# A change to a kernel

A Trainium2 kernel in Tile. Each change is traced through the code before it is run; then its result is given, and at the end why.

## The inputs

From the reference program:

~~~python
D_MODEL = 1024
BATCH = 1
SEQ = 512
DEPTH = 1
D_CONV = D_MODEL // 2
CONV_WIDTH = 31
M_INNER = D_MODEL // 2
M_HEADS = 4
M_HEAD_DIM = M_INNER // M_HEADS
QK_CONV_WIDTH = 4
CHUNK = 64
N_GROUPS = 4
E_PER_GROUP = 8
N_EXPERTS = N_GROUPS * E_PER_GROUP
TOP_K = 2
D_EXPERT = D_MODEL // 2
EXPERT_ROWS = 128
RMS_EPS = 1e-6
LN_EPS = 1e-5
IN_WIDTHS = (D_CONV, D_CONV, M_INNER, M_INNER, M_INNER, M_INNER, M_HEADS, M_HEADS, D_MODEL, D_MODEL)
D_IN = 2 * D_CONV + 4 * M_INNER + 2 * M_HEADS + 2 * D_MODEL
DEPTH_2 = 2
N_A_LAYERS = DEPTH_2 // 2
N_B_LAYERS = DEPTH_2 - N_A_LAYERS
A_HEADS = 8
A_DK = 128
A_DV = 128
A_CONV = 4
A_CHUNK = 64
A_QK = A_HEADS * A_DK
A_V = A_HEADS * A_DV
A_IN = 2 * A_QK + 2 * A_V + 2 * A_HEADS
B_HEADS = 16
B_KV_HEADS = 4
B_GROUP = B_HEADS // B_KV_HEADS
B_DH = 64
B_WINDOW = 128
B_BLOCK = 128
FFN_DIM = 2816
FFN_CONV = 3
EPS = 1e-6
_drawn_inputs = setup_inputs
def setup_inputs(seed=0):
    out = dict(first_inputs(seed))
    for name, value in second_inputs(seed + 1).items():
        if name != "x":
            out[name + "_2"] = value
    return out
def setup_inputs(seed=0):
    import zlib
    import numpy as np
    out = dict(_drawn_inputs(seed))
    spreads = {}
    factors = {'g_norm1': 6.671,
     'conv_dw_b': 5.256,
     'conv_ln_g': 8.0,
     'conv_ln_b': 6.669,
     'qk_conv_b': 7.338,
     'm_norm_g': 8.0,
     'g_norm2': 3.239,
     'b_rg': 8.0,
     'b_re': 8.0,
     'kv_norm_2': 3.631,
     'kv_b_2': 3.668,
     'b_norm_2': 6.147,
     'b_b_q_2': 8.0,
     'b_b_o_2': 9.834,
     'f_conv_b_2': 2.992,
     'b_sinks_2': 7.7}
    for name, (base, spread) in spreads.items():
        noise = np.random.default_rng([zlib.crc32(name.encode()), seed]).standard_normal(out[name].shape)
        drawn = base * np.exp(spread * noise) if base else spread * noise
        out[name] = __import__('jax').numpy.asarray(drawn.astype(out[name].dtype))
    for name, factor in factors.items():
        out[name] = (out[name] * factor).astype(out[name].dtype)
    return out
~~~

## The kernel

This version passes the check below. Parts that the changes do not touch are left out, as marked.

~~~python
from contextlib import ExitStack
import numpy as np
import concourse.bass as bass
import concourse.tile as tile
from concourse import mybir
from concourse.masks import make_identity
F32 = mybir.dt.float32
F32R = mybir.dt.float32r
I32 = mybir.dt.int32
U8 = mybir.dt.uint8
ACTF = mybir.ActivationFunctionType
ALU = mybir.AluOpType
AX = mybir.AxisListType
PSUM = bass.MemoryType.PSUM
DRAM = bass.MemoryType.DRAM
T = 512
NT = 4
D = 1024
KD = 8
EPS = 1e-6
class Net:
    def __init__(self, ctx, tc, a):
        self.ctx, self.tc, self.nc, self.a = ctx, tc, tc.nc, a
        self.pools = {}
        self.n = 0
    def pool(self, name, bufs=1, space=None, ctx=None):
        kw = {} if space is None else {"space": space}
        p = (ctx or self.ctx).enter_context(self.tc.tile_pool(name=name, bufs=bufs, **kw))
        self.pools[name] = p
        return p
    def tl(self, pool, tag, shape, dt=F32, bufs=None):
        self.n += 1
        kw = {} if bufs is None else {"bufs": bufs}
        return self.pools[pool].tile(shape, dt, tag=tag, name=f"{tag}_{self.n}", **kw)
    def act(self, dt=F32, shape=(128, T)):
        return self.tl("act", "act", list(shape), dt)
    def small(self, shape, dt=F32, tag="small"):
        n = 1
        for x in shape[1:]:
            n *= x
        if n >= 64:
            return self.act(dt, shape)
        return self.tl("small", f"{tag}{shape[1:]}{dt}", list(shape), dt)
    def const(self, name, shape, dt=F32):
        return self.pools["cst"].tile(list(shape), dt, name=name, tag=name)
    def setup(self, raw=5, w=3, res=10):
        nc = self.nc
        self.pool("cst", 1)
        self.pool("small", 8)
        self.pool("res", res)
        self.pool("w", w)
        self.pool("raw", raw)
        self.pool("dram", 1, DRAM)
        self.ident = self.const("ident", [128, 128])
        make_identity(nc, self.ident)
        self.ones = self.const("ones", [128, 1])
        nc.gpsimd.memset(self.ones, 1.0)
        self.pick = self.const("pick", [40, 8], F32R)
        z = self.small([40, 8])
        nc.vector.memset(z, 0.0)
        nc.vector.tensor_copy(out=z[0:8], in_=self.ident[0:8, 0:8])
        nc.vector.tensor_copy(out=z[32:40], in_=self.ident[32:40, 32:40])
        nc.scalar.copy(out=self.pick, in_=z)
    def res(self):
        return self.tl("res", "res", [128, T])
    def mm_ps(self):
        return self.tl("ps", "mm", [128, T], F32, bufs=3)
    def wk_ps(self):
        return self.tl("ps", "wk", [128, T], F32, bufs=self.n_wk)
    def raw(self, src, n):
        t = self.tl("raw", "raw", [128, 2048])
        self.nc.sync.dma_start(out=t[:, :n], in_=src)
        return t
    def split_w(self, src, n):
        hi = self.tl("w", "whi", [128, 1024], F32R)
        lo = self.tl("w", "wlo", [128, 1024], F32R)
        self.split(hi[:, :n], lo[:, :n], src)
        return hi, lo
    def split(self, hi, lo, src):
        self.nc.scalar.copy(out=hi, in_=src)
        self.nc.vector.tensor_tensor(out=lo, in0=src, in1=hi.bitcast(F32), op=ALU.subtract)
    def split_act(self, src, scale=None):
        hi, lo = self.act(F32R), self.act(F32R)
        if scale is None:
            self.split(hi, lo, src)
        else:
            self.nc.scalar.activation(out=hi, in_=src, func=ACTF.Copy, scale=scale)
            self.nc.vector.scalar_tensor_tensor(
                out=lo, in0=src, scalar=scale, in1=hi.bitcast(F32), op0=ALU.mult, op1=ALU.subtract)
        return hi, lo
    def dense(self, p, w, x, first=True, last=True, off=0):
        wh, wl = w
        n = len(x)
        mm = self.nc.tensor.matmul
        for k, (xh, xl) in enumerate(x):
            s = slice(off + k * 128, off + (k + 1) * 128)
            mm(out=p, lhsT=wh[:, s], rhs=xh, start=first and k == 0, stop=False)
            mm(out=p, lhsT=wh[:, s], rhs=xl, start=False, stop=False)
            mm(out=p, lhsT=wl[:, s], rhs=xh, start=False, stop=last and k == n - 1)
    def rsqrt_cols(self, x, n, scale, eps):
        y = self.small([128, n], tag="rsqrt")
        for _ in self.rsqrt_steps(y, x, n, scale, eps):
            pass
        return y
    def rsqrt_steps(self, out, x, n, scale, eps):
        nc = self.nc
        v, i, y, h = self.small([128, n]), self.small([128, n], I32), self.small([128, n]), self.small([128, n])
        nc.vector.tensor_scalar(out=v, in0=x, scalar1=scale, scalar2=eps, op0=ALU.mult, op1=ALU.add)
        yield
        nc.vector.tensor_scalar(out=i, in0=v.bitcast(I32), scalar1=1, scalar2=None, op0=ALU.logical_shift_right)
        nc.vector.tensor_scalar(out=h, in0=v, scalar1=-0.5, scalar2=None, op0=ALU.mult)
        yield
        nc.vector.tensor_scalar(out=y.bitcast(I32), in0=i, scalar1=-1.0, scalar2=float(0x5F3759DF),
                                op0=ALU.mult, op1=ALU.add)
        yield
        for j in range(3):
            t = self.small([128, n])
            nc.vector.tensor_tensor(out=t, in0=y, in1=y, op=ALU.mult)
            yield
            nc.vector.tensor_tensor(out=t, in0=t, in1=h, op=ALU.mult)
            yield
            y2 = out if j == 2 else self.small([128, n])
            nc.vector.scalar_tensor_tensor(out=y2, in0=t, scalar=1.5, in1=y, op0=ALU.add, op1=ALU.mult)
            y = y2
            yield
    def colsums(self, p, src, first=True, last=True, c0=0):
        for i in range(NT):
            self.nc.tensor.matmul(out=p[:, c0 + i:c0 + i + 1], lhsT=src[:, i * 128:(i + 1) * 128], rhs=self.ones,
                                  start=first and i == 0, stop=last and i == NT - 1)
    def sumsq(self, p, hs, gain=None, c0=0, first=True, last=True, direct=False):
        nc = self.nc
        acc = None
        for k, h in enumerate(hs):
            sq = self.act()
            nc.scalar.activation(out=sq, in_=h, func=ACTF.Square, scale=1.0 if gain is None else gain[:, k:k + 1])
            if direct:
                self.colsums(p, sq, first and k == 0, last and k == len(hs) - 1, c0)
            elif k == 0:
                acc = sq
            elif k < len(hs) - 1:
                nc.vector.tensor_tensor(out=acc, in0=acc, in1=sq, op=ALU.add)
            else:
                self.colsums(p, acc, first, False, c0)
                self.colsums(p, sq, False, last, c0)
    def bcast_cols(self, r):
        p = self.wk_ps()
        for i in range(NT):
            self.nc.tensor.matmul(out=p[:, i * 128:(i + 1) * 128], lhsT=r[:, i:i + 1].to_broadcast([128, 128]),
                                  rhs=self.ident, start=True, stop=True)
        return p
    def bcast_sb(self, r):
        pb = self.bcast_cols(r)
        rb = self.act()
        self.nc.scalar.copy(out=rb, in_=pb)
        return rb
    def rms(self, hs, eps=EPS, direct=False):
        p = self.wk_ps()
        self.sumsq(p, hs, direct=direct)
        r = self.rsqrt_cols(p[:, :NT], NT, 1.0 / D, eps)
        return r, self.bcast_sb(r)
    def narrow(self, src, n, x):
        nc = self.nc
        mm = nc.tensor.matmul
# ... lines 164 to 172 left out
        nc.scalar.copy(out=t[:2 * n], in_=p[:2 * n])
# ... lines 174 to 177 left out
        return o
    def conv(self, z, taps, bias=None):
        nc = self.nc
        n = len(taps)
# ... lines 182 to 191 left out
    def ffn(self, hs, gain, w_up, taps, bias, w_down):
        nc = self.nc
        x = [self.split_act(hs[k], gain[:, k:k + 1]) for k in range(KD)]
        _, rb = self.rms(hs)
        NP = 22
# ... lines 197 to 225 left out
        return hs
def merge(*gens, fill=None):
    lists = [(g, n) for g, n in gens if g is not None]
    m = len(lists)
# ... lines 230 to 240 left out
class Delta:
    def delta_consts(self):
        nc = self.nc
        t, c, x, lo, up = (self.act(I32, (128, 128)) for _ in range(5))
# ... lines 245 to 257 left out
    def rows(self, name, p, n):
        nc = self.nc
        t = self.pools["act"].tile([40, T], F32R, tag=name, name=name, bufs=1)
        nc.gpsimd.memset(t.bitcast(F32), 0.0)
        nc.scalar.copy(out=t[0:n], in_=p[0:n])
        nc.vector.tensor_tensor(out=t[32:32 + n], in0=p[0:n], in1=t[0:n].bitcast(F32), op=ALU.subtract)
        return t
    def row_bcast(self, p, rows, h):
        self.nc.tensor.matmul(out=p, lhsT=self.pick[:, h:h + 1].to_broadcast([40, 128]), rhs=rows, start=True, stop=True)
    def delta(self, x2, gf, x, sums, w_gate16, w_head, taps, dtB, alogB, onorm, w_out):
        nc = self.nc
        mm = nc.tensor.matmul
        p = self.narrow(w_gate16, 16, x)
        r1, r = self.two_norms(sums)
        rb = self.bcast_sb(r)
        self.dl_x, self.dl_rb, self.dl_taps, self.dl_on = x, rb, taps, onorm
        ot = [None] * 8
        st = [{} for _ in range(8)]
        raws = {}
# ... lines 277 to 280 left out
        G = {}
# ... lines 282 to 297 left out
        mm(out=pg[:, 0:32], lhsT=self.tri, rhs=g2, start=True, stop=True)
        mm(out=pg[:, 32:64], lhsT=self.ones.to_broadcast([128, 128]), rhs=g2, start=True, stop=True)
# ... lines 300 to 312 left out
        for _ in qkv(0):
# ... lines 314 to 316 left out
        fill = self.dl_gates(w_head, ot, on)
# ... lines 318 to 323 left out
        new = []
        todo = []
        def finish():
            k, p, wp = todo.pop(0)
            self.dense(p, wp, on[7:], first=False, off=7 * 128)
            t, h = self.act(), self.res()
            nc.vector.scalar_tensor_tensor(out=t, in0=x2[k], scalar=gf[:, k:k + 1], in1=rb1, op0=ALU.mult, op1=ALU.mult)
            nc.vector.tensor_tensor(out=h, in0=p, in1=t, op=ALU.add)
            new.append(h)
# ... lines 333 to 356 left out
        nc.vector.reciprocal(out=q, in_=d)
# ... lines 358 to 375 left out
    def dl_tile(self, w):
        nc = self.nc
        wp = self.split_w(w, 1024)
        p = self.mm_ps()
        self.dense(p, wp, self.dl_x)
        z = self.act()
        nc.vector.tensor_tensor(out=z, in0=p, in1=self.dl_rb, op=ALU.mult)
        return z
    def dl_proj(self, s, h, w_head, raws):
        nc = self.nc
        w = self.raw(w_head(h), 2048)
        for t, n in enumerate("qkv"):
# ... lines 388 to 399 left out
            yield
    def dl_gates(self, w_head, ot, on):
        nc = self.nc
        for h in range(8):
# ... lines 404 to 418 left out
    def dl_pre(self, s, h):
        nc, G = self.nc, self.G
        mm = nc.tensor.matmul
        b3 = lambda t: t.rearrange("p (n c) -> p n c", n=NT)
        col = lambda n: G[n][:, :, h]
# ... lines 424 to 450 left out
        nc.scalar.copy(out=kT, in_=pk2)
# ... lines 452 to 459 left out
        DT = self.act()
# ... lines 461 to 470 left out
        vt = self.act()
        nc.scalar.copy(out=vt, in_=pv)
# ... lines 473 to 490 left out
        mm = nc.tensor.matmul
# ... lines 492 to 500 left out
        def put(t, l, j, p):
            m = self.masks[:, 2 * l + j].rearrange("p (g c) -> p g c", c=1 << l)
            nc.vector.copy_predicated(out=half(t, l, j), mask=m.unsqueeze(1).to_broadcast([128, NT, 64 >> l, 1 << l]),
                                      data=p)
# ... lines 505 to 535 left out
        nc.scalar.copy(out=kc, in_=pc)
        s["kc"], s["U"] = kc, Um
        yield
    def dl_scan(self, s, h, ot):
        nc, G = self.nc, self.G
        mm = nc.tensor.matmul
        b3 = lambda t: t.rearrange("p (n c) -> p n c", n=NT)
        bl = lambda t, n: t[:, n * 128:n * 128 + 128]
        po = self.tl("ps", "po", [128, T], F32, bufs=1)
        S = None
        for n in range(NT):
            pv = self.wk_ps()
            mm(out=pv[:, :128], lhsT=bl(s["U"], n), rhs=bl(s["vt"], n), start=True, stop=n == 0)
            if n:
                mm(out=pv[:, :128], lhsT=bl(s["kc"], n), rhs=S, start=False, stop=True)
            vn = self.tl("small", "s128", [128, 128], F32, bufs=6)
            nc.vector.tensor_scalar(out=vn, in0=pv[:, :128], scalar1=G["beta"][:, n, h:h + 1], scalar2=None, op0=ALU.mult)
            if n:
                mm(out=bl(po, n), lhsT=bl(s["qd"], n), rhs=S, start=True, stop=False)
            mm(out=bl(po, n), lhsT=bl(s["aT"], n), rhs=vn, start=n == 0, stop=True)
            if n < NT - 1:
                pS = pv[:, 128:256]
                mm(out=pS, lhsT=bl(s["kd"], n), rhs=vn, start=True, stop=True)
                S2 = self.tl("small", "s128", [128, 128], F32, bufs=6)
                if n:
                    nc.vector.scalar_tensor_tensor(out=S2, in0=S, scalar=G["egl"][:, n, h:h + 1], in1=pS,
                                                   op0=ALU.mult, op1=ALU.add)
                else:
                    nc.vector.tensor_copy(out=S2, in_=pS)
                S = S2
            yield
        ss = self.small([128, NT])
        for n in range(NT):
            j = self.tl("small", "s128", [128, 128], F32, bufs=6)
            nc.scalar.activation(out=j, in_=bl(po, n), func=ACTF.Square, accum_out=ss[:, n:n + 1])
        t, t2 = self.small([128, NT]), self.small([128, NT])
        nc.vector.tensor_tensor(out=t, in0=ss, in1=s["rq"], op=ALU.mult)
        nc.vector.tensor_tensor(out=t2, in0=t, in1=s["rq"], op=ALU.mult)
        ro = self.rsqrt_cols(t2, NT, 1.0 / 128, EPS)
        f = self.small([128, NT])
        nc.vector.tensor_tensor(out=f, in0=ro, in1=s["rq"], op=ALU.mult)
        o = self.act()
        nc.vector.tensor_tensor(out=b3(o), in0=b3(po), in1=f.unsqueeze(2).to_broadcast([128, NT, 128]), op=ALU.mult)
        ot[h] = o
        yield
class Attn:
    def attn_consts(self):
        nc = self.nc
        d = self.const("distM", [128, 256])
        nc.gpsimd.iota(d, pattern=[[-1, 256]], base=128, channel_multiplier=1,
                       allow_small_or_imprecise_dtypes=True)
        nc.gpsimd.affine_select(out=d, in_=d, pattern=[[-1, 256]], compare_op=ALU.is_ge, fill=1e30,
                                base=128, channel_multiplier=1)
        nc.gpsimd.affine_select(out=d, in_=d, pattern=[[1, 256]], compare_op=ALU.is_ge, fill=1e30,
                                base=-1, channel_multiplier=-1)
        self.distM = d
        self.qscale = self.const("qscale", [128, KD])
        self.nslope = self.const("nslope", [128, 16])
        for h in range(16):
            slope = 2.0 ** (-(h + 1) / 2)
            nc.gpsimd.memset(self.nslope[:, h:h + 1], -slope)
            o = 64 * (h % 2)
            nc.gpsimd.memset(self.qscale[o:o + 64, h // 2:h // 2 + 1], 0.125 / slope)
    def attn(self, hs, g_kv, g_q, w_k, b_k, w_v, bvB, w_q, b_q, sinkB, w_o, b_o):
        nc = self.nc
        mm = nc.tensor.matmul
        x = [self.split_act(hs[k], g_kv[:, k:k + 1]) for k in range(KD)]
        r, rb = self.rms(hs)
        bq = self.small([128, KD])
        nc.vector.tensor_tensor(out=bq, in0=b_q, in1=self.qscale, op=ALU.mult)
        nsink = self.small([128, 16])
        nc.vector.tensor_scalar(out=nsink, in0=sinkB, scalar1=-1.0, scalar2=None, op0=ALU.mult)
        kk = [None] * 4
        w = self.raw(w_k, 2048)
        for j in range(2):
            wp = self.split_w(w[:, j * 1024:(j + 1) * 1024], 1024)
            p = self.mm_ps()
            self.dense(p, wp, x)
            z = self.act()
            nc.vector.tensor_tensor(out=z, in0=p, in1=rb, op=ALU.mult)
            for e in range(2):
                t = kk[2 * j + e] = self.act()
                for o in range(2):
                    nc.scalar.activation(out=t[64 * o:64 * o + 64], in_=z[64 * e:64 * e + 64], func=ACTF.Identity,
                                         bias=b_k[64 * e:64 * e + 64, j:j + 1])
        w = self.raw(w_v, 2048)
        wv = [self.split_w(w[:, j * 1024:(j + 1) * 1024], 1024) for j in range(2)]
        vt = []
        for i in range(NT):
            p = self.mm_ps()
            for k in range(KD):
                xh, xl = x[k]
                wh, wl = wv[k // 4]
                ws = slice((k % 4) * 256, (k % 4) * 256 + 256)
                ts = slice(i * 128, i * 128 + 128)
                mm(out=p[:, :256], lhsT=xh[:, ts], rhs=wh[:, ws], start=k == 0, stop=False)
                mm(out=p[:, :256], lhsT=xh[:, ts], rhs=wl[:, ws], start=False, stop=False)
                mm(out=p[:, :256], lhsT=xl[:, ts], rhs=wh[:, ws], start=False, stop=k == KD - 1)
            if i % 2 == 0:
                v2 = self.act()
            v = v2[:, (i % 2) * 256:(i % 2) * 256 + 256]
            nc.vector.scalar_tensor_tensor(out=v, in0=p[:, :256], scalar=r[:, i:i + 1], in1=bvB,
                                           op0=ALU.mult, op1=ALU.add)
            vt.append(v)
        x = [self.split_act(hs[k], g_q[:, k:k + 1]) for k in range(KD)]
        oT = []
        qs, raws = {}, {}
        def q_tile(m):
            g, j = divmod(m, 2)
            if j == 0:
                raws[g] = self.raw(w_q(g), 2048)
            wp = self.split_w(raws[g][:, j * 1024:(j + 1) * 1024], 1024)
            p = self.mm_ps()
            self.dense(p, wp, x)
            z = self.act()
            nc.vector.tensor_tensor(out=z, in0=p, in1=rb, op=ALU.mult)
            q = self.act()
            nc.scalar.activation(out=q, in_=z, func=ACTF.Identity, scale=self.qscale[:, m:m + 1], bias=bq[:, m:m + 1])
            qs[m] = q
        new, todo, raws_o = [], [], {}
        def o_start(m):
            if m % 2 == 0:
                raws_o[0] = self.raw(w_o(m // 2), 2048)
            todo.append((m, self.mm_ps(), self.split_w(raws_o[0][:, (m % 2) * 1024:(m % 2) * 1024 + 1024], 1024)))
        def o_part(i, k0, k1):
            _, p, wp = todo[i]
            self.dense(p, wp, oT[k0:k1], first=k0 == 0, last=k1 == KD, off=k0 * 128)
        def o_end(k0):
            m, p, _ = todo[0]
            o_part(0, k0, KD)
            h = self.res()
            nc.vector.scalar_tensor_tensor(out=h, in0=p, scalar=b_o[:, m:m + 1], in1=hs[m], op0=ALU.add, op1=ALU.add)
            new.append(h)
            todo.pop(0)
        q_tile(0)
        q_tile(1)
        st = []
        for i in range(18):
            if i < 16:
                g, n = divmod(i, NT)
                if n == 0:
                    oT += [(self.act(F32R), self.act(F32R)) for _ in range(2)]
                st.append((g, n) + self.attn_scores(g, n, [qs[2 * g], qs[2 * g + 1]], kk[g], nsink, sinkB))
            if i % 2 == 0 and i // 2 + 2 < KD:
                q_tile(i // 2 + 2)
            if 11 < i < 15:
                o_start(i - 12)
                o_part(i - 12, 0, 4)
            if i > 14:
                o_part(i - 15, 4, 6)
            if i > 1:
                self.attn_values(*st.pop(0), vt, oT)
        for m in range(KD):
            if m > 2:
                o_start(m)
            o_end(6 if m < 3 else 0)
        return new
    def attn_scores(self, g, n, qs, kk, nsink, sinkB):
        nc = self.nc
        mm = nc.tensor.matmul
        nk = 256 if n else 128
        k0 = (n - 1) * 128 if n else 0
        dm = self.distM[:, 256 - nk:]
        qt = slice(n * 128, n * 128 + 128)
        mx = self.small([128, 4])
        ss = []
        for j in range(2):
            p = self.wk_ps()
            s = self.act()
            for o in range(2):
                h = 2 * j + o
                c = slice(o * 256, o * 256 + nk)
                r = slice(64 * o, 64 * o + 64)
                mm(out=p[:, c], lhsT=qs[j][r, qt], rhs=kk[r, k0:k0 + nk], start=True, stop=True)
                nc.vector.tensor_tensor_reduce(out=s[:, c], in0=p[:, c], in1=dm, scale=1.0, scalar=-3e38,
                                               op0=ALU.subtract, op1=ALU.max, accum_out=mx[:, h:h + 1])
            ss.append(s)
        hsl = slice(4 * g, 4 * g + 4)
        nm = self.small([128, 4])
        nc.vector.tensor_tensor(out=mx, in0=mx, in1=self.nslope[:, hsl], op=ALU.mult)
        nc.vector.tensor_tensor(out=nm, in0=mx, in1=nsink[:, hsl], op=ALU.min)
        es = self.small([128, 4])
        nc.vector.tensor_tensor(out=es, in0=nm, in1=sinkB[:, hsl], op=ALU.add)
        den = self.small([128, 4])
        nc.scalar.activation(out=es, in_=es, func=ACTF.Exp)
        for j in range(2):
            for o in range(2):
                c = slice(o * 256, o * 256 + nk)
                hh = 2 * j + o
                nc.scalar.activation(out=ss[j][:, c], in_=ss[j][:, c], func=ACTF.Exp,
                                     scale=2.0 ** (-(4 * g + hh + 1) / 2), bias=nm[:, hh:hh + 1], accum_out=den[:, hh:hh + 1])
        nc.vector.tensor_tensor(out=den, in0=den, in1=es, op=ALU.add)
        rd = self.small([128, 4])
        nc.vector.reciprocal(out=rd, in_=den)
        return ss, rd
    def attn_values(self, g, n, ss, rd, vt, oT):
        nc = self.nc
        mm = nc.tensor.matmul
        nb = 2 if n else 1
        qt = slice(n * 128, n * 128 + 128)
        po = self.wk_ps()
        for j in range(2):
            pt = self.wk_ps()
            pts = self.act()
            for o in range(2):
                for b in range(nb):
                    c = slice(o * 256 + b * 128, o * 256 + b * 128 + 128)
                    nc.tensor.transpose(out=pt[:, c], in_=ss[j][:, c], identity=self.ident)
            if nb == 2:
                if j == 0:
                    nc.vector.tensor_copy(out=pts, in_=pt)
                else:
                    nc.scalar.copy(out=pts, in_=pt)
            else:
                v3 = lambda t: t.rearrange("p (o k) -> p o k", o=2)[:, :, :128]
                if j == 0:
                    nc.vector.tensor_copy(out=v3(pts), in_=v3(pt))
                else:
                    nc.scalar.copy(out=v3(pts), in_=v3(pt))
            for o in range(2):
                hh = 2 * j + o
                for b in range(nb):
                    c = slice(o * 256 + b * 128, o * 256 + b * 128 + 128)
                    mm(out=po[:, hh * 64:hh * 64 + 64], lhsT=pts[:, c],
                       rhs=vt[n - nb + 1 + b][:, g * 64:g * 64 + 64], start=b == 0, stop=b == nb - 1)
        ot = self.act()
        nc.vector.tensor_tensor(out=ot[:, :256].rearrange("p (h d) -> p h d", h=4),
                                in0=po[:, :256].rearrange("p (h d) -> p h d", h=4),
                                in1=rd.unsqueeze(2).to_broadcast([128, 4, 64]), op=ALU.mult)
        pq = self.wk_ps()
        for j in range(2):
            nc.tensor.transpose(out=pq[:, j * 128:j * 128 + 128], in_=ot[:, j * 128:j * 128 + 128],
                                identity=self.ident)
        for j in range(2):
            hi, lo = oT[2 * g + j]
            self.split(hi[:, qt], lo[:, qt], pq[:, j * 128:j * 128 + 128])
def chain(*gens):
    for g in gens:
        yield from g
class Mixer:
    def ada_step(self, acc, w, cs, k):
        nc = self.nc
        if k == 0:
            nc.vector.tensor_scalar(out=acc, in0=w, scalar1=cs[:, k:k + 1], scalar2=None, op0=ALU.mult)
        else:
            nc.vector.scalar_tensor_tensor(out=acc, in0=w, scalar=cs[:, k:k + 1], in1=acc, op0=ALU.mult, op1=ALU.add)
    def ada_sum(self, accs):
        p = self.wk_ps()
        for j, t in enumerate(accs):
            self.nc.tensor.matmul(out=p[:, j:j + 1], lhsT=t, rhs=self.ones, start=True, stop=True)
        return p
    def ada_put(self, mod, p, b_ada, c, n):
        self.nc.vector.tensor_tensor(out=mod[:, c:c + n], in0=p[:, :n], in1=b_ada[:, c:c + n], op=ALU.add)
    def ada_part(self, w_ada, parts, cs, b_ada, mod):
        for i in parts:
            acc = self.tl("ada", "acc", [128, 1024], F32, 1)
            for k in range(KD):
                w = self.tl("ada", "ada", [128, 1024])
                self.nc.sync.dma_start(out=w, in_=w_ada(i, k // 2)[:, (k % 2) * 1024:(k % 2) * 1024 + 1024])
                self.ada_step(acc, w, cs, k)
                yield
            p = self.ada_sum([acc[:, j * 128:j * 128 + 128] for j in range(8)])
            self.ada_put(mod, p, b_ada, i * 8, 8)
            yield
    def ada_first(self, w_ada, cs, b_ada, mod, g_norm1, g1, xs, ts):
# ... lines 801 to 806 left out
        for k in range(KD):
            if k % 2 == 0:
                w = self.raw(w_ada(1, k // 2), 2048)
            self.ada_step(acc, w[:, (k % 2) * 1024:(k % 2) * 1024 + 1024], cs, k)
            if k > 1:
                next(norm, None)
                next(norm, None)
        for _ in norm:
            pass
        rb = self.bcast_sb(r)
# ... lines 817 to 840 left out
    def halved(self, name, t):
        o = self.const(name, t.shape)
        self.nc.vector.tensor_scalar(out=o, in0=t, scalar1=0.5, scalar2=None, op0=ALU.mult)
        return o
    def glu_conv(self, wab, x, taps, bias, us):
        nc = self.nc
        for i in range(4):
# ... lines 848 to 859 left out
            yield
    def long_conv(self, us, taps, bias, ys):
        nc = self.nc
        n = 31
# ... lines 864 to 892 left out
        rb = self.bcast_cols(r)
# ... lines 894 to 900 left out
    def ml_gates(self, w8, x, bifB):
        nc = self.nc
        mm = nc.tensor.matmul
# ... lines 904 to 917 left out
        mm(out=pb[:, :16], lhsT=self.tri, rhs=f2(sp), start=True, stop=False)
        mm(out=pb[:, :16], lhsT=self.ones.to_broadcast([128, 128]), rhs=f2(c), start=False, stop=True)
        u = self.const("ml_u", [128, NT, 4])
        nb = self.const("ml_nb", [128, NT, 4])
# ... lines 922 to 927 left out
        nc.scalar.copy(out=ur[0:4], in_=pr[0:4])
# ... lines 929 to 939 left out
        self.ml_u, self.ml_M, self.ml_em = u, self.rows("ml_rows", M, 4), em
    def ml_proj(self, s, h, w_kqv, x, taps, bias):
        nc = self.nc
        for j in range(2):
# ... lines 944 to 966 left out
    def ml_head(self, s, h, g, out):
        nc = self.nc
        mm = nc.tensor.matmul
# ... lines 970 to 973 left out
        for n in range(NT):
# ... lines 975 to 987 left out
            P = self.act()
# ... lines 989 to 993 left out
        po, pd = self.wk_ps(), self.wk_ps()
# ... lines 995 to 1004 left out
        nc.vector.reciprocal(out=r, in_=mx)
        st = self.small([128, NT, 6])
# ... lines 1007 to 1021 left out
        pt = self.wk_ps()
# ... lines 1023 to 1028 left out
    def sig_tiles(self, ws, x, n, out):
        nc = self.nc
        for i in range(n // 2):
            w = self.raw(ws(i), 2048)
            for e in range(2):
                wp = self.split_w(w[:, e * 1024:(e + 1) * 1024], 1024)
                p = self.mm_ps()
                self.dense(p, wp, x)
                s = self.act()
                nc.scalar.activation(out=s, in_=p, func=ACTF.Tanh, scale=0.5)
                out.append(s)
                yield
    def mixer(self, c):
# ... lines 1042 to 1048 left out
        SP, DVE = mybir.EngineType.SP, mybir.EngineType.DVE
        with self.tc.manual_schedule(engines={SP}):
# ... lines 1051 to 1065 left out
        st = [{} for _ in range(4)]
# ... lines 1067 to 1072 left out
        dense = chain(self.sig_tiles(c["w_o"], x, 4, so), self.sig_tiles(c["w_ga"], x, 8, sga),
                      self.sig_tiles(c["w_gb"], x, 8, sgb))
        merge((conv, 19 * 1.25), (chain(*head), 20 * 1.25), (dense, 20))
        hs = []
# ... lines 1077 to 1080 left out
        for _ in self.conv_ln(ys, c["ln_g"], c["ln_b"], ya):
# ... lines 1082 to 1117 left out
NE = 32
R = 84
GR = 3
BIG = 1024.0
FAR = 4096.0
class Moe:
    def moe_prep(self):
        nc = self.nc
        c = {}
        for name, n, pattern, base, ch in (("rev", NE, [[-1, NE]], NE, 0), ("slot", R, [[1, R]], -int(BIG), 0),
                                           ("tokv", NT, [[-256, NT]], int(FAR), -2)):
            c[name] = self.const(name, [128, n])
            nc.gpsimd.iota(c[name], pattern=pattern, base=base, channel_multiplier=ch, allow_small_or_imprecise_dtypes=True)
        self.rev, self.slot, self.tokv = c["rev"], c["slot"], c["tokv"]
        self.yd = self.pools["dram"].tile([2 * T, D], F32, name="yd")
        self.qd = self.pools["dram"].tile([128, NE * 8], F32, name="qd")
        self.od = self.pools["dram"].tile([128, 16], F32, name="od")
# ... lines 1135 to 1148 left out
    def moe_feed(self, k, x):
# ... lines 1150 to 1161 left out
        elif k == KD - 1:
            self.colsums(self.lg, sq, False, True, 144)
    def moe_rows(self, x1, rb, hT):
        nc = self.nc
        hs = []
        def scaled(k):
            t, h = self.act(), self.act()
            nc.vector.tensor_tensor(out=t, in0=x1[k], in1=rb, op=ALU.mult)
            nc.scalar.activation(out=h, in_=t, func=ACTF.Identity, scale=self.gg2[:, k:k + 1], bias=self.sh2[:, k:k + 1])
            hs.append(h)
# ... lines 1172 to 1198 left out
    def router(self, r, out):
        nc = self.nc
        mm = nc.tensor.matmul
# ... lines 1202 to 1207 left out
        G, E = L[:, :, 0:4], L[:, :, 4:36]
# ... lines 1209 to 1212 left out
        off = self.small([128, NT * 4])
# ... lines 1214 to 1225 left out
        OH, C = self.small([128, NT, NE]), self.small([128, NT + 1, NE])
# ... lines 1227 to 1231 left out
        mm(out=pp[:, :128], lhsT=self.stri, rhs=f2(OH), start=True, stop=False)
# ... lines 1233 to 1236 left out
        mm(out=pp[:, :128], lhsT=one, rhs=f2(C)[:, :128], start=False, stop=True)
        mm(out=pp[:, 128:128 + NE], lhsT=one, rhs=C[:, NT], start=True, stop=True)
        ps = self.act()
        nc.scalar.copy(out=ps[:, :128 + NE], in_=pp[:, :128 + NE])
# ... lines 1241 to 1246 left out
    def router_rest(self, G, gm, m0, m1, oh, pp):
        nc = self.nc
        mm = nc.tensor.matmul
        d, eg = self.small([128, NT, 4]), self.small([128, NT, 4])
        se, pg, dm, ex, s1, rs = (self.small([128, NT], tag="wt") for _ in range(6))
# ... lines 1252 to 1254 left out
        nc.vector.reciprocal(out=pg, in_=se)
# ... lines 1256 to 1259 left out
        nc.vector.reciprocal(out=rs, in_=s1)
# ... lines 1261 to 1263 left out
        V = []
# ... lines 1265 to 1280 left out
        nb = -(-T // R) - 1
# ... lines 1282 to 1301 left out
    def places(self, s, q):
        self.nc.vector.tensor_tensor(out=s, in0=self.slot.unsqueeze(1).to_broadcast([128, NT, R]),
                                     in1=q.unsqueeze(2).to_broadcast([128, NT, R]), op=ALU.is_equal)
    def ex_rows(self, hT, qs, xs):
        nc = self.nc
        n = len(qs)
# ... lines 1308 to 1310 left out
        for k in range(KD):
# ... lines 1312 to 1320 left out
            yield s
    def three(self, outs, l, w, first, last):
        (lh, ll), (wh, wl) = l, w
        for p, (x, y) in enumerate(((lh, wh), (lh, wl), (ll, wh))):
            for i, o in enumerate(outs):
                self.nc.tensor.matmul(out=o[:R], lhsT=x, rhs=y[:, i * T:(i + 1) * T], start=first and p == 0,
                                      stop=last and p == 2)
# ... lines 1328 to 1343 left out
    def ex_turn(self, a):
        nc = self.nc
        p = self.tl("ps", "xg", [128, T], F32, bufs=2)
        for k in range(4):
            nc.tensor.transpose(out=p[:, k * R:(k + 1) * R], in_=a[:R, k * 128:k * 128 + 128], identity=self.ident[:R, :R])
        ah, al = self.act(F32R), self.act(F32R)
        self.split(ah[:, :4 * R], al[:, :4 * R], p[:, :4 * R])
        return ah, al
# ... lines 1352 to 1370 left out
        for _ in rows:
            pass
        a = t = None
        def side(q):
            nonlocal t
            next(rows, None)
            if q == 1 and a is not None:
                t = self.ex_turn(a)
# ... lines 1379 to 1412 left out
    def moe_combine(self, x1, mod, gf, gain):
# ... lines 1414 to 1427 left out
        sums = self.wk_ps()
        def first(j):
            for i in range(NT):
                a, b = ys[j, i, 0], ys[j, i, 1]
                nc.scalar.activation(out=a, in_=a, func=ACTF.Copy, scale=self.wt[:, i, 0:1])
                nc.vector.scalar_tensor_tensor(out=b, in0=b, scalar=self.wt[:, i, 1:2], in1=a, op0=ALU.mult, op1=ALU.add)
        def second(k):
            p = self.mm_ps() if k % 2 else self.wk_ps()
            for i in range(NT):
                c = (k % 4) * 128
                nc.tensor.transpose(out=p[:, i * 128:i * 128 + 128], in_=ys[k // 4, i, 1][:, c:c + 128], identity=self.ident)
            t = self.res()
            nc.vector.scalar_tensor_tensor(out=t, in0=p, scalar=mod[:, 40 + k:41 + k], in1=x1[k], op0=ALU.mult,
                                           op1=ALU.add)
            x2.append(t)
        def third(k):
            x.append(self.split_act(x2[k], gg[:, k:k + 1]))
            sq = self.act()
            nc.scalar.activation(out=sq, in_=x2[k], func=ACTF.Square)
            for i in range(NT):
                nc.tensor.matmul(out=sums[:, 2 * i:2 * i + 2], lhsT=sq[:, i * 128:i * 128 + 128], rhs=g2[:, k],
                                 start=k + i == 0, stop=k == KD - 1 and i == NT - 1)
# ... lines 1450 to 1453 left out
        with self.tc.manual_schedule(engines={mybir.EngineType.PE}):
# ... lines 1455 to 1459 left out
    def two_norms(self, sums):
        nc = self.nc
        sv = sums[:, :8].rearrange("p (n c) -> p c n", c=2)
        v = self.small([128, 2, NT])
        t = self.small([128, NT])
        nc.vector.tensor_scalar(out=v[:, 0], in0=sv[:, 0], scalar1=1.0 / D, scalar2=EPS, op0=ALU.mult, op1=ALU.add)
        nc.vector.tensor_scalar(out=t, in0=v[:, 0], scalar1=EPS, scalar2=None, op0=ALU.mult)
        nc.vector.scalar_tensor_tensor(out=v[:, 1], in0=sv[:, 1], scalar=1.0 / D, in1=t, op0=ALU.mult, op1=ALU.add)
        rr = self.rsqrt_cols(v.rearrange("p c n -> p (c n)"), 8, 1.0, 0.0)
        return rr[:, 0:4], rr[:, 4:8]
VEC = [("c", 8), ("b_ada", 48), ("g_norm1", 8), ("g_norm2", 8), ("g_final", 8), ("dw_b", 4), ("ln_g", 4), ("ln_b", 4),
# ... lines 1471 to 1473 left out
ROW = [("b_if", 8), ("b_r", 36), ("dt", 8), ("alog", 8), ("sink", 16), ("b_v", 256)]
def views(t, spec):
    out, o = {}, 0
    for name, n in spec:
        out[name] = t[:, o:o + n]
        o += n
    return out
# ... lines 1481 to 1488 left out
        def load_consts():
            nc.sync.dma_start(out=vec[:, 64:], in_=a["vec"][:, 64:])
            nc.sync.dma_start(out=row, in_=a["row"].to_broadcast([128, nr]))
# ... lines 1492 to 1550 left out
    def tiles(w):
        k, n = w.shape
        return w.reshape(k // 128, 128, n // 128, 128).transpose(2, 1, 0, 3).reshape(n // 128, 128, k)
    def pairs(t):
        return t.reshape(len(t) // 2, 2, 128, -1).transpose(0, 2, 1, 3).reshape(len(t) // 2, 128, -1)
# ... lines 1556 to 1592 left out
def kernel(**inputs):
# ... lines 1594 to 1597 left out
    for name, x in host_layout({k: np.asarray(v) for k, v in inputs.items()}).items():
        arrays[f"in_{name}_dram"] = x
        args[name] = nc.dram_tensor(f"in_{name}_dram", x.shape, mybir.dt.from_np(x.dtype), kind="ExternalInput").ap()
    args["out"] = nc.dram_tensor("out_0_dram", (KD, 128, T), F32, kind="ExternalOutput").ap()
# ... lines 1602 to 1606 left out
~~~

## The check

Each version is built for the chip and then run in the instruction-level simulator with its race detector on. The run must end, and the outputs must be finite and agree with the reference within bounds. A version can fail by a data race, a semaphore race, a deadlock, NaN or inf, wrong values, a read of memory that it has not written, or a refusal by the build. The simulator fills memory that was never written with NaN and refuses most reads of bytes that still belong to an earlier tile. Tile gives a tile its slot at its first write; tiles of one tag take their slots in the order in which the code first writes them, while other ready work may be reordered; a deadlock over slots is found when the kernel is built. The race detector takes semaphore waits and drains, with what follows from them, as order. Queue order serves between TensorE's matmuls and transposes, except in the row-tile case below; on another engine it does not order a compute instruction's write after an earlier compute instruction's read, whatever the distance. It also counts as data races, when nothing orders them, two engines on one PSUM bank and 32-partition quadrant, reads included; two matmuls from different row tiles of one tiling mode into one bank and quadrant; and two Pool instructions in which different Q7 cores both read or both write the same 16 partitions, the cores being counted from each operand's start partition. A wait on an engine's compute instruction covers its earlier compute instructions. Most reads of SBUF or PSUM bytes last written under another tensor's name are refused, padding included.

## Change 1, to the kernel above

~~~diff
--- before.py
+++ after.py
@@ -89,14 +89,20 @@
                 out=lo, in0=src, scalar=scale, in1=hi.bitcast(F32), op0=ALU.mult, op1=ALU.subtract)
         return hi, lo
     def dense(self, p, w, x, first=True, last=True, off=0):
+        for _ in self.dense_steps(p, w, x, first, last, off):
+            pass
+    def dense_steps(self, p, w, x, first=True, last=True, off=0):
         wh, wl = w
         n = len(x)
         mm = self.nc.tensor.matmul
         for k, (xh, xl) in enumerate(x):
             s = slice(off + k * 128, off + (k + 1) * 128)
             mm(out=p, lhsT=wh[:, s], rhs=xh, start=first and k == 0, stop=False)
+            yield
             mm(out=p, lhsT=wh[:, s], rhs=xl, start=False, stop=False)
+            yield
             mm(out=p, lhsT=wl[:, s], rhs=xh, start=False, stop=last and k == n - 1)
+            yield
     def rsqrt_cols(self, x, n, scale, eps):
         y = self.small([128, n], tag="rsqrt")
         for _ in self.rsqrt_steps(y, x, n, scale, eps):
@@ -578,6 +584,8 @@
         nc.vector.tensor_tensor(out=b3(o), in0=b3(po), in1=f.unsqueeze(2).to_broadcast([128, NT, 128]), op=ALU.mult)
         ot[h] = o
         yield
+NB = 16
+FILL = 12 * [(4, 4, 4)] + 3 * [(4, 4, 3)] + 4 * [(2, 2, 2)]
 class Attn:
     def attn_consts(self):
         nc = self.nc
@@ -618,6 +626,7 @@
                 for o in range(2):
                     nc.scalar.activation(out=t[64 * o:64 * o + 64], in_=z[64 * e:64 * e + 64], func=ACTF.Identity,
                                          bias=b_k[64 * e:64 * e + 64, j:j + 1])
+        xq = [self.split_act(hs[k], g_q[:, k:k + 1]) for k in range(KD)]
         w = self.raw(w_v, 2048)
         wv = [self.split_w(w[:, j * 1024:(j + 1) * 1024], 1024) for j in range(2)]
         vt = []
@@ -637,79 +646,96 @@
             nc.vector.scalar_tensor_tensor(out=v, in0=p[:, :256], scalar=r[:, i:i + 1], in1=bvB,
                                            op0=ALU.mult, op1=ALU.add)
             vt.append(v)
-        x = [self.split_act(hs[k], g_q[:, k:k + 1]) for k in range(KD)]
-        oT = []
-        qs, raws = {}, {}
-        def q_tile(m):
-            g, j = divmod(m, 2)
-            if j == 0:
-                raws[g] = self.raw(w_q(g), 2048)
-            wp = self.split_w(raws[g][:, j * 1024:(j + 1) * 1024], 1024)
-            p = self.mm_ps()
-            self.dense(p, wp, x)
-            z = self.act()
-            nc.vector.tensor_tensor(out=z, in0=p, in1=rb, op=ALU.mult)
-            q = self.act()
-            nc.scalar.activation(out=q, in_=z, func=ACTF.Identity, scale=self.qscale[:, m:m + 1], bias=bq[:, m:m + 1])
-            qs[m] = q
-        new, todo, raws_o = [], [], {}
-        def o_start(m):
+        qs, oT, new, held, raws = {}, [], [], {}, {}
+        def weights(src, m):
             if m % 2 == 0:
-                raws_o[0] = self.raw(w_o(m // 2), 2048)
-            todo.append((m, self.mm_ps(), self.split_w(raws_o[0][:, (m % 2) * 1024:(m % 2) * 1024 + 1024], 1024)))
-        def o_part(i, k0, k1):
-            _, p, wp = todo[i]
-            self.dense(p, wp, oT[k0:k1], first=k0 == 0, last=k1 == KD, off=k0 * 128)
-        def o_end(k0):
-            m, p, _ = todo[0]
-            o_part(0, k0, KD)
+                raws[0] = self.raw(src(m // 2), 2048)
+            return self.split_w(raws[0][:, (m % 2) * 1024:(m % 2) * 1024 + 1024], 1024)
+        def prep(kind, m):
+            if kind < 2:
+                return weights(w_q if kind == 0 else w_o, m)
+        def turn(kind, m, wp):
+            if kind == 0:
+                p = self.mm_ps()
+                yield from self.dense_steps(p, wp, xq)
+                z = self.act()
+                nc.vector.tensor_tensor(out=z, in0=p, in1=rb, op=ALU.mult)
+                q = self.act()
+                nc.scalar.activation(out=q, in_=z, func=ACTF.Identity, scale=self.qscale[:, m:m + 1],
+                                     bias=bq[:, m:m + 1])
+                qs[m] = q
+            elif kind == 1:
+                held[m] = self.mm_ps(), wp
+                yield from self.dense_steps(held[m][0], wp, oT[:4], last=False)
+            else:
+                yield from self.dense_steps(*held[m], oT[4:6], first=False, last=False, off=512)
+        def turns(units):
+            w = prep(*units[0])
+            for u, nxt in zip(units, units[1:] + [None]):
+                w2 = prep(*nxt) if nxt else None
+                yield from turn(*u, w)
+                w = w2
+        def fill(n):
+            for _ in range(n):
+                next(work, None)
+        work = turns([(0, m) for m in range(KD)] + [(1, m) for m in range(3)] + [(2, m) for m in range(3)])
+        with self.tc.manual_schedule(engines={mybir.EngineType.PE}):
+            fill(49)
+            st = {}
+            for i in range(NB + 3):
+                if i < NB:
+                    g, n = divmod(i, NT)
+                    if n == 0:
+                        oT += [(self.act(F32R), self.act(F32R)) for _ in range(2)]
+                    st[i] = dict(g=g, n=n)
+                    self.attn_scores(st[i], [qs[2 * g], qs[2 * g + 1]], kk[g], nsink, sinkB)
+                fill(FILL[i][0])
+                if 0 <= i - 1 < NB:
+                    self.attn_turn(st[i - 1])
+                fill(FILL[i][1])
+                if 0 <= i - 2 < NB:
+                    self.attn_values(st[i - 2], vt)
+                fill(FILL[i][2])
+                if 0 <= i - 3:
+                    self.attn_out(st.pop(i - 3), oT)
+            for _ in work:
+                pass
+        for m in range(KD):
+            if m in held:
+                p, wp = held[m]
+                self.dense(p, wp, oT[6:], first=False, off=768)
+            else:
+                wp = weights(w_o, m)
+                p = self.mm_ps()
+                self.dense(p, wp, oT)
             h = self.res()
             nc.vector.scalar_tensor_tensor(out=h, in0=p, scalar=b_o[:, m:m + 1], in1=hs[m], op0=ALU.add, op1=ALU.add)
             new.append(h)
-            todo.pop(0)
-        q_tile(0)
-        q_tile(1)
-        st = []
-        for i in range(18):
-            if i < 16:
-                g, n = divmod(i, NT)
-                if n == 0:
-                    oT += [(self.act(F32R), self.act(F32R)) for _ in range(2)]
-                st.append((g, n) + self.attn_scores(g, n, [qs[2 * g], qs[2 * g + 1]], kk[g], nsink, sinkB))
-            if i % 2 == 0 and i // 2 + 2 < KD:
-                q_tile(i // 2 + 2)
-            if 11 < i < 15:
-                o_start(i - 12)
-                o_part(i - 12, 0, 4)
-            if i > 14:
-                o_part(i - 15, 4, 6)
-            if i > 1:
-                self.attn_values(*st.pop(0), vt, oT)
-        for m in range(KD):
-            if m > 2:
-                o_start(m)
-            o_end(6 if m < 3 else 0)
         return new
-    def attn_scores(self, g, n, qs, kk, nsink, sinkB):
-        nc = self.nc
-        mm = nc.tensor.matmul
+    def attn_scores(self, s, qs, kk, nsink, sinkB):
+        nc = self.nc
+        g, n = s["g"], s["n"]
         nk = 256 if n else 128
         k0 = (n - 1) * 128 if n else 0
         dm = self.distM[:, 256 - nk:]
         qt = slice(n * 128, n * 128 + 128)
         mx = self.small([128, 4])
-        ss = []
-        for j in range(2):
+        ss = s["s"] = []
+        col = [slice(j * 256, j * 256 + nk) for j in range(2)]
+        ps = []
+        for o in range(2):
             p = self.wk_ps()
-            s = self.act()
-            for o in range(2):
+            r = slice(64 * o, 64 * o + 64)
+            for j in range(2):
+                nc.tensor.matmul(out=p[:, col[j]], lhsT=qs[j][r, qt], rhs=kk[r, k0:k0 + nk], start=True, stop=True)
+            ps.append(p)
+        for o in range(2):
+            t = self.act()
+            for j in range(2):
                 h = 2 * j + o
-                c = slice(o * 256, o * 256 + nk)
-                r = slice(64 * o, 64 * o + 64)
-                mm(out=p[:, c], lhsT=qs[j][r, qt], rhs=kk[r, k0:k0 + nk], start=True, stop=True)
-                nc.vector.tensor_tensor_reduce(out=s[:, c], in0=p[:, c], in1=dm, scale=1.0, scalar=-3e38,
+                nc.vector.tensor_tensor_reduce(out=t[:, col[j]], in0=ps[o][:, col[j]], in1=dm, scale=1.0, scalar=-3e38,
                                                op0=ALU.subtract, op1=ALU.max, accum_out=mx[:, h:h + 1])
-            ss.append(s)
+            ss.append(t)
         hsl = slice(4 * g, 4 * g + 4)
         nm = self.small([128, 4])
         nc.vector.tensor_tensor(out=mx, in0=mx, in1=self.nslope[:, hsl], op=ALU.mult)
@@ -717,57 +743,55 @@
         es = self.small([128, 4])
         nc.vector.tensor_tensor(out=es, in0=nm, in1=sinkB[:, hsl], op=ALU.add)
         den = self.small([128, 4])
+        for o in range(2):
+            for j in range(2):
+                h = 2 * j + o
+                nc.scalar.activation(out=ss[o][:, col[j]], in_=ss[o][:, col[j]], func=ACTF.Exp,
+                                     scale=2.0 ** (-(4 * g + h + 1) / 2), bias=nm[:, h:h + 1], accum_out=den[:, h:h + 1])
         nc.scalar.activation(out=es, in_=es, func=ACTF.Exp)
-        for j in range(2):
-            for o in range(2):
-                c = slice(o * 256, o * 256 + nk)
-                hh = 2 * j + o
-                nc.scalar.activation(out=ss[j][:, c], in_=ss[j][:, c], func=ACTF.Exp,
-                                     scale=2.0 ** (-(4 * g + hh + 1) / 2), bias=nm[:, hh:hh + 1], accum_out=den[:, hh:hh + 1])
         nc.vector.tensor_tensor(out=den, in0=den, in1=es, op=ALU.add)
-        rd = self.small([128, 4])
-        nc.vector.reciprocal(out=rd, in_=den)
-        return ss, rd
-    def attn_values(self, g, n, ss, rd, vt, oT):
-        nc = self.nc
-        mm = nc.tensor.matmul
-        nb = 2 if n else 1
-        qt = slice(n * 128, n * 128 + 128)
-        po = self.wk_ps()
+        s["rd"] = self.small([128, 4])
+        nc.vector.reciprocal(out=s["rd"], in_=den)
+    def attn_turn(self, s):
+        nc = self.nc
+        nb = 2 if s["n"] else 1
+        pts = s["p"] = []
         for j in range(2):
             pt = self.wk_ps()
-            pts = self.act()
+            t = self.act()
             for o in range(2):
                 for b in range(nb):
                     c = slice(o * 256 + b * 128, o * 256 + b * 128 + 128)
-                    nc.tensor.transpose(out=pt[:, c], in_=ss[j][:, c], identity=self.ident)
-            if nb == 2:
-                if j == 0:
-                    nc.vector.tensor_copy(out=pts, in_=pt)
-                else:
-                    nc.scalar.copy(out=pts, in_=pt)
+                    nc.tensor.transpose(out=pt[:, c], in_=s["s"][j][:, c], identity=self.ident)
+            v = lambda x: x if nb == 2 else x.rearrange("p (o k) -> p o k", o=2)[:, :, :128]
+            if j == 0:
+                nc.vector.tensor_copy(out=v(t), in_=v(pt))
             else:
-                v3 = lambda t: t.rearrange("p (o k) -> p o k", o=2)[:, :, :128]
-                if j == 0:
-                    nc.vector.tensor_copy(out=v3(pts), in_=v3(pt))
-                else:
-                    nc.scalar.copy(out=v3(pts), in_=v3(pt))
-            for o in range(2):
-                hh = 2 * j + o
-                for b in range(nb):
-                    c = slice(o * 256 + b * 128, o * 256 + b * 128 + 128)
-                    mm(out=po[:, hh * 64:hh * 64 + 64], lhsT=pts[:, c],
-                       rhs=vt[n - nb + 1 + b][:, g * 64:g * 64 + 64], start=b == 0, stop=b == nb - 1)
-        ot = self.act()
-        nc.vector.tensor_tensor(out=ot[:, :256].rearrange("p (h d) -> p h d", h=4),
+                nc.scalar.copy(out=v(t), in_=v(pt))
+            pts.append(t)
+    def attn_values(self, s, vt):
+        nc = self.nc
+        g, n = s["g"], s["n"]
+        nb = 2 if n else 1
+        po = self.wk_ps()
+        for hh in range(4):
+            for b in range(nb):
+                c = slice((hh // 2) * 256 + b * 128, (hh // 2) * 256 + b * 128 + 128)
+                nc.tensor.matmul(out=po[:, hh * 64:hh * 64 + 64], lhsT=s["p"][hh % 2][:, c],
+                                 rhs=vt[n - nb + 1 + b][:, g * 64:g * 64 + 64], start=b == 0, stop=b == nb - 1)
+        s["o"] = self.act()
+        nc.vector.tensor_tensor(out=s["o"][:, :256].rearrange("p (h d) -> p h d", h=4),
                                 in0=po[:, :256].rearrange("p (h d) -> p h d", h=4),
-                                in1=rd.unsqueeze(2).to_broadcast([128, 4, 64]), op=ALU.mult)
+                                in1=s["rd"].unsqueeze(2).to_broadcast([128, 4, 64]), op=ALU.mult)
+    def attn_out(self, s, oT):
+        n = s["n"]
+        qt = slice(n * 128, n * 128 + 128)
         pq = self.wk_ps()
         for j in range(2):
-            nc.tensor.transpose(out=pq[:, j * 128:j * 128 + 128], in_=ot[:, j * 128:j * 128 + 128],
-                                identity=self.ident)
+            self.nc.tensor.transpose(out=pq[:, j * 128:j * 128 + 128], in_=s["o"][:, j * 128:j * 128 + 128],
+                                     identity=self.ident)
         for j in range(2):
-            hi, lo = oT[2 * g + j]
+            hi, lo = oT[2 * s["g"] + j]
             self.split(hi[:, qt], lo[:, qt], pq[:, j * 128:j * 128 + 128])
 def chain(*gens):
     for g in gens:
~~~

### Trace

1. The hunks, in order.
 - `dense` now drains a generator `dense_steps` that yields after each matmul.
 - New globals `NB = 16` and `FILL`.
 - `xq` splits move in front of the V stage (16 `act` tiles, F32R).
 - The Q, attention and O stages are rewritten. `weights`, `prep`, `turn`, `turns` and `fill` feed single matmuls (tags `whi`, `wlo`, `raw`, `mm`) inside `manual_schedule(engines={PE})`.
 - `attn_scores` takes one `wk` bank per `o`; its `act` tiles are indexed by `o`, with columns by `j`.
 - `attn_values` is divided into `attn_turn`, `attn_values` and `attn_out`, at lags 1, 2 and 3.

2. `dense` through the generator. `for _ in self.dense_steps(...): pass` issues the same three matmuls per k with the same flags, so its other callers get the same stream.

3. Does `fill` deliver each Q tile in time? A Q unit yields 24 times, and the code after its last yield (`z`, `q`, `qs[m] = q`) runs on the next call. `fill(49)` therefore makes 24 + 24 calls, and call 49 finishes q1 and issues q2's first matmul. `qs[0]` and `qs[1]` exist at i=0. Each of the first 12 trips adds 12 calls: 97 before i=4 (4·24+1, q3 finished), 145 before i=8 (q5 finished), 193 before i=12 (q7 finished). Each lands exactly on the needed count, so no lookup misses.

4. Does an O matmul read `oT` before it is written? Call 193 falls in the third fill of i=11 and starts unit (1,0) with `oT[:4]`. Group 1 ends at unit 7, whose `attn_out` was traced at i=10. Those four pairs are fully written. Units (1,m) take 3·12 = 36 calls, so (2,0) starts at call 229. After i=14 the count is 193+33 = 226; the first fill of i=15 reaches 228 and the second 230. `oT[4:6]` needs unit 11, output at i=14. It precedes. `oT[6:]` is used only after the loop, whose last trip i=18 runs `attn_out` of unit 15.

5. Counts at the end. `FILL` has 12+3+4 = 19 entries for `NB + 3` = 19 trips. Total yields are 192+36+18 = 246; the calls total 193+33+24 = 250, and `next(work, None)` absorbs the extra ones.

6. The O accumulation. k 0–3 uses `first=True, last=False`; k 4–5 uses `first=False, last=False, off=512`; k 6–7 uses `first=False, off=768`. The offsets equal 128·k. Each of the three groups has its own `mm` tile and therefore its own bank. The Trainium skill's PSUM page says a start flag clears the written bits of one bank's quadrants only, so interleaved matmuls into `wk` banks leave these sums alone.

7. Weight slots. `turns` prepares the next unit before running the current one: two live `whi`/`wlo` pairs for Q. At unit (1,1) the prepared o2 makes three live pairs (o0, o1, o2), against `w=3` in the signature; q7's pair is already past its last matmul in PE order. Kind 2 prepares nothing. After the loop m=0 to 2 finish before `weights(w_o, 3)`. The call that passes `w` to `setup` is not visible, but the old code also held three O pairs at i=14. `raws[0]` is replaced only at even m, after the previous pair's odd half is split; m=3 takes the odd half of the tile loaded for m=2.

8. `mm` slots: three. The held O tiles take all three once q7's is read into `z`. m=3 asks after m=0's `h` has been traced, so the release precedes the request.

9. Could moving `xq` ahead of V stop the slots? V's matmul i=3 needs the `mm` slot of i=0, freed by the write into the first `v2`, and `v2` comes after all of `xq` in tag order. The live `act` tiles there are x 16, kk 4, rb 1, xq 16 and v2 1: 38. The `act` pool's size is in the left-out lines. The old loop at i=10 gives a comparison, counted in written order: xq 16, oT 8, three score pairs 6, qs 3, kk 2, vt 2, rb 1: 38 as well. The old code passes, so the moved split likely fits too: in written order it asks for no more.

10. The new loop's peak in `act`, at i=11 before `xq` dies: xq 16, oT 8, kk 2, rb 1, vt 2, qs 3, scores of 11: 2, scores of 10 turning into transposed tiles: 2, transposed tiles of 9: 2, output of 8: 1. That is 39, one above the count of step 9. Does another stage show room? `mixer` keeps x and its 20 gate tiles in an `act` pool of its own, so its count says nothing about room in this one. This stays a small open risk.

11. The `small` pool, [128,4] tag, 8 slots. At `attn_scores` of unit i+2, `rd` of i and i+1 live, plus mx, nm, es, den, rd: 7. `attn_values` still uses `rd` at lag 2. It fits.

12. `wk` banks with PE in fixed order. Each `wk` tile's reader (DVE or ACT) depends only on PE work already issued: scores by `tensor_tensor_reduce`, `pt` by the copies, `po` by the multiply, `pq` by `split`. `attn_scores` writes two tiles before their readers are traced, yet those reads need no later PE instruction. No cycle appears through `wk`.

13. Row tiles. `r = slice(64 * o, ...)` gives row tile 0 or 64. For one o both j matmuls go to one bank with the same row tile; the other o goes to `ps[1]`, another live tile and another bank. The skill's PSUM page forbids different row tiles in one bank at once, and the loop order `for o ... p = self.wk_ps()` keeps them apart. On reuse of a bank the new write waits for the old tile's reads, which follow its matmuls.

14. Bank sharing by engines. DVE reads `ps[0]` while PE writes `ps[1]`: different banks. In `attn_turn` j=0 is read by DVE and j=1 by ACT, from separate `pt` tiles. `attn_out` has ACT and DVE both reading `pq`, as `split` did before; for each j DVE's operand `hi` comes from ACT's copy of that j, so it follows that read by data dependence, and ACT's copy for j=1 against DVE's read for j=0 is left to Tile, which serializes same-bank pairs within a tile.

15. Head mapping. The score of head h = 2j+o sits in `ss[o]`, columns 256j. `attn_turn` transposes `s["s"][o]` block by block, same columns. `attn_values` takes `s["p"][hh % 2]` at `(hh // 2) * 256`: o and j of the same head. `den`, `nm`, `rd` and `po` columns use h. `s["o"]` columns 128j hold heads 2j and 2j+1, going to `oT[2g + j]`. Values are unchanged.

16. Unwritten bytes for n=0. `nk` = 128, so each tile holds columns 0–127 and 256–383. Exp uses `col[j]`; the view `[:, :, :128]` copies exactly those, and b takes only 0 in the matmuls. Nothing else is read. `es` moved to a later Exp is still written before `den + es`.

17. Weighing. No definite fault turned up. The riskiest new access is O's early read of `oT[:4]` at call 193, closed by `attn_out` of unit 7 at i=10. What remains is slot pressure in `act` under fixed PE order, whose room is inferred. The forecast is that the version passes, with a build-time slot deadlock as the likeliest miss.

Verdict before the run: it passes the check (chance of passing: 83 in 100).

### Result

The version passed the check.

## Why change 1 passed

A near version read memory that it had not written, or went out of bounds:

~~~text
RuntimeError: Attempt to read data for sbuf tensor act_4165_17882 (id: 3386) accessed memory that's potentially conflicting with
  - act_3966_17065 (line 34, 
~~~

From that version to this one (the hunks that bear on the fault; 3 others are left out):

~~~diff
--- before.py
+++ after.py
@@ -586,5 +586,5 @@
         yield
 NB = 16
-FILL = (4, 4, 4)
+FILL = 12 * [(4, 4, 4)] + 3 * [(4, 4, 3)] + 4 * [(2, 2, 2)]
 class Attn:
     def attn_consts(self):
@@ -681,5 +681,5 @@
         work = turns([(0, m) for m in range(KD)] + [(1, m) for m in range(3)] + [(2, m) for m in range(3)])
         with self.tc.manual_schedule(engines={mybir.EngineType.PE}):
-            fill(50)
+            fill(49)
             st = {}
             for i in range(NB + 3):
@@ -690,11 +690,11 @@
                     st[i] = dict(g=g, n=n)
                     self.attn_scores(st[i], [qs[2 * g], qs[2 * g + 1]], kk[g], nsink, sinkB)
-                fill(FILL[0])
+                fill(FILL[i][0])
                 if 0 <= i - 1 < NB:
                     self.attn_turn(st[i - 1])
-                fill(FILL[1])
+                fill(FILL[i][1])
                 if 0 <= i - 2 < NB:
                     self.attn_values(st[i - 2], vt)
-                fill(FILL[2])
+                fill(FILL[i][2])
                 if 0 <= i - 3:
                     self.attn_out(st.pop(i - 3), oT)
~~~

The deciding place is the partial output sum, `dense_steps(*held[m], oT[4:6], first=False, last=False, off=512)`. Each of its matmuls streams all 512 columns of an `oT` tile. Pairs 4 and 5 receive their last 128 columns from unit 11, in `attn_out` at i=14, which is traced after that trip's third fill. Under `manual_schedule` PE keeps the traced order, and no later write can serve an earlier-traced read.

The first such matmul is call 229: 8·24 = 192, plus 3·12 = 36, plus one. In the passing version 49 + 12·12 + 3·11 = 226 calls precede that `attn_out`; at i=15 `(2, 2, 2)` reaches 228 and then 230. The read follows the write.

The near version made 50 + 15·12 = 230 calls by then, so calls 229 and 230 read `oT[4]` with its last block unwritten. The refused `act_4165_17882` is likely a tile of that pair, and `act_3966_17065` likely the slot's earlier owner; the message does not name the line of the read. By count, `fill(49)` with twelve per trip would reach 229 and still fail, while 50 with `(4, 4, 3)` would stop at 227 (not run). The entries `3 * [(4, 4, 3)]` decide it. The rule is the checker's, shown in the message: most reads of bytes that still belong to an earlier tile are refused.

On a chip. No chip run of this version is shown, and a pass in the simulator leaves that open.

The trace in hindsight. Step 4 decided it; its counts 226, 228, 229 and 230 hold.

The "oT 8" of steps 9 and 10 holds: the third group's four tiles take slots only at their first write, by unit 8's output, which comes after the moments counted.

Step 17 names "O's early read of `oT[:4]` at call 193" as riskiest. That read is the twelfth call after unit 7's `attn_out`, made when 181 calls had been issued; call 229 is the third after unit 11's.

The pass settles the open slot doubt for the build. Step 10's remark on `mixer` and step 12's `wk` argument rest partly on left-out lines.

To carry over. When a generator feeds matmuls into a loop under a fixed PE order, count its calls up to each late-written operand's last block, and compare with the first call that reads that whole tile.
